# A change to a kernel

A Trainium2 kernel in Tile. Each change is traced through the code before it is run; then its result is given, and at the end why.

## The inputs

From the reference program:

~~~python
D_MODEL = 1024
BATCH = 1
SEQ = 2048
DEPTH = 1
D_MIX = D_MODEL
DN_WIDTH = D_MIX // 2
DN_HEADS = 4
DN_HEAD_DIM = DN_WIDTH // DN_HEADS
CONV_K = 4
DN_CHUNK = 64
SGU_WIDTH = D_MIX - DN_WIDTH
SGU_GROUPS = 4
SGU_GROUP_DIM = SGU_WIDTH // SGU_GROUPS
SGU_CHUNK = 128
IN_COLS = 4 * DN_WIDTH + 2 * DN_HEADS + 2 * SGU_WIDTH
MOE_GROUPS = 8
EXPERTS_PER_GROUP = 8
N_EXPERTS = MOE_GROUPS * EXPERTS_PER_GROUP
TOP_K = 2
D_EXPERT = D_MODEL // 2
MOE_BLOCK = 128
DEEPNORM_ALPHA = (2.0 * DEPTH) ** 0.25
DEEPNORM_BETA = (8.0 * DEPTH) ** -0.25
LN_EPS = 1e-5
RMS_EPS = 1e-6
kernel_name = "hybrid_deltanet_sgu_hmoe_deepnorm"
_first_inputs = setup_inputs
_narrow_inputs = setup_inputs
~~~

The reference program's inputs, by name, type and shape:

~~~text
x: float32 [1, 2048, 1024]
w_in: float32 [1, 1024, 3080]
conv_w: float32 [1, 4, 1536]
a_log: float32 [1, 4]
dt_bias: float32 [1, 4]
dn_norm_w: float32 [1, 128]
sgu_ln_g: float32 [1, 512]
sgu_ln_b: float32 [1, 512]
w_spatial: float32 [1, 4, 128, 128]
b_spatial: float32 [1, 4, 128]
w_out: float32 [1, 1024, 1024]
ln1_g: float32 [1, 1024]
ln1_b: float32 [1, 1024]
w_router_group: float32 [1, 1024, 8]
b_router_group: float32 [1, 8]
w_router_expert: float32 [1, 1024, 64]
b_router_expert: float32 [1, 64]
w_gate: float32 [1, 64, 1024, 512]
w_up: float32 [1, 64, 1024, 512]
w_down: float32 [1, 64, 512, 1024]
ln2_g: float32 [1, 1024]
ln2_b: float32 [1, 1024]
~~~

## The kernel

This version passes the check below. Parts that the changes do not touch are left out, as marked.

~~~python
import math
from contextlib import ExitStack
import numpy as np
import concourse.bass as bass
import concourse.tile as tile
from concourse import mybir
from concourse.masks import make_identity
F32 = mybir.dt.float32
FR = mybir.dt.float32r
BF = mybir.dt.bfloat16
I32 = mybir.dt.int32
U32 = mybir.dt.uint32
# ... lines 13 to 15 left out
PSUM = bass.MemoryType.PSUM
P = 128
D = 1024
S = 2048
NT = S // P
CH = 512
NCH = S // CH
TPC = CH // P
H = 4
KD = D // P
NE = 64
# ... lines 27 to 30 left out
NF = 4
NBIG = 5
RUN = (NE - NF - NBIG) // NBIG
BLOCKS = NF + NBIG * (RUN + 2)
# ... lines 35 to 41 left out
class Threads:
# ... lines 43 to 45 left out
    def add(self, gen, prio, delay=0):
        s = [prio, self.t + delay, gen, True]
        self.side.append(s)
        self.side.sort(key=lambda x: x[0])
        return s
    def step(self, s):
        r = next(s[2], None)
        if r is None:
            s[3] = False
            self.side.remove(s)
            return
        pe, lat = r
        self.t = max(self.t, s[1]) + pe
        s[1] = self.t + lat
    def ready(self):
        for s in self.side:
# ... lines 62 to 73 stand in the diff
    def finish(self, *streams):
        self.until(lambda: not any(s[3] for s in (streams or self.side)))
    def until(self, cond):
        while not cond():
            s = self.ready()
            if s is None:
                s = min(self.side, key=lambda x: x[1])
            self.step(s)
class K:
    def __init__(self, tc, ins, out, scr):
        self.tc, self.nc, self.i, self.out, self.scr = tc, tc.nc, ins, out, scr
    def split(self, hi, lo, src):
        nc = self.nc
        nc.scalar.activation(hi, src, AF.Copy)
        nc.vector.tensor_tensor(lo, src, hi.bitcast(F32), OP.subtract)
    def mm3(self, out, xh, xl, wh, wl, start, stop):
        nc = self.nc
        nc.tensor.matmul(out, xh, wh, start=start, stop=False)
        nc.tensor.matmul(out, xh, wl, start=False, stop=False)
        nc.tensor.matmul(out, xl, wh, start=False, stop=stop)
    def consts(self, pool):
# ... lines 95 to 101 left out
    def mixer(self, base, keep, moe_load):
        tc, nc, I = self.tc, self.nc, self.i
        ident = self.ident
        hb = [P, H, P]
        CB = 16
        NB = P // CB
# ... lines 108 to 110 left out
        right = ExitStack()
        left = ExitStack()
        def pool(ctx, name, bufs, side, space=None):
            kw = {"space": space} if space is not None else {}
            return ctx.enter_context(tc.tile_pool(name=name, bufs=bufs, side=side, reuse_waits="tile", **kw))
        fp = pool(right, "m_f", 4, "right")
        tp = pool(right, "m_t", 2, "right")
        sp = pool(right, "m_s", 2, "right")
        psall = ExitStack()
        psb = pool(psall, "m_pb", 4, "left", PSUM)
        psd = pool(psall, "m_pd", 4, "left", PSUM)
        cp = pool(left, "m_c", 1, "left")
        xp = pool(left, "m_x", 4, "left")
        wp = pool(left, "m_w", 2, "left")
        bp = pool(left, "m_b", 2, "left")
        def prefill():
            if prefills:
                dst, src = prefills.pop()
# ... lines 129 to 131 left out
        def rows(v):
            return bc(v.unsqueeze(2), hb)
        class Feed:
            def __init__(f, wp, pieces, parts, depth=2, ahead=2, width=WP):
                f.parts, f.width = parts, width
                f.wp, f.src, f.raw, f.out, f.depth, f.ahead = wp, list(pieces), [], [], depth, ahead
                f.next_load = f.next_split = f.next_get = 0
                f.limit = len(f.src)
            def load(f):
                while f.next_load < len(f.src) and f.next_load < f.next_split + f.depth:
                    ap, n, width, dst = f.src[f.next_load]
                    r = f.wp.tile([P, f.width], F32, tag="raw", bufs=f.depth, name="wr")
                    rv = r[:, :n * width].rearrange("p (k n) -> p k n", k=n)
                    nc.sync.dma_start(rv, ap)
                    f.raw.append(rv)
                    f.next_load += 1
            def split(f):
                ap, n, width, dst = f.src[f.next_split]
                if dst is None:
                    hi = f.wp.tile([P, f.width], FR, tag="hi", bufs=f.parts, name="whi")[:, :n * width].rearrange("p (k n) -> p k n", k=n)
                    lo = f.wp.tile([P, f.width], FR, tag="lo", bufs=f.parts, name="wlo")[:, :n * width].rearrange("p (k n) -> p k n", k=n)
                else:
                    hi, lo = dst()
                f.load()
                self.split(hi, lo, f.raw.pop(0))
                f.out.append((hi, lo))
                f.next_split += 1
                f.load()
            def get(f):
                f.next_get += 1
                while f.next_split < min(f.limit, f.next_get + f.ahead):
                    f.split()
                return f.out.pop(0)
        GV = [(0, 4), (4, 4)]
        def xtile():
            return (xp.tile([P, 2, CH], FR, tag="xh", name="xh"), xp.tile([P, 2, CH], FR, tag="xl", name="xl"))
        def pieces(c):
            xq = [(I["xT"][c, :, 2 * q:2 * q + 2, :], 2, CH, xtile) for q in range(4)]
            wv = [(I["w_v"][0, :, k:k + n, :], n, 260, None) for k, n in GV]
            pcs = [xq[0], wv[0], xq[1], xq[2], wv[1], xq[3]]
# ... lines 172 to 178 stand in the diff
        feed.split()
        ones = cp.tile([P, P], F32, name="ones")
        nc.vector.memset(ones, 1.0)
        tri = cp.tile([P, P], F32, name="tri")
        nc.gpsimd.affine_select(tri, ones, pattern=[[1, P]], compare_op=OP.is_ge, fill=0.0,
                                base=0, channel_multiplier=-1)
        gts = cp.tile([P, P], F32, name="gts")
        nc.gpsimd.affine_select(gts, ones, pattern=[[-1, P]], compare_op=OP.is_gt, fill=0.0,
                                base=0, channel_multiplier=1)
        convw = cp.tile([P, 12, 4], F32, name="convw")
        nc.sync.dma_start(convw, I["conv_w"])
        alog = cp.tile([P, H], F32, name="alog")
        nc.sync.dma_start(alog, I["a_log"].partition_broadcast(P))
        dtb = cp.tile([P, H], F32, name="dtb")
        nc.sync.dma_start(dtb, I["dt_b"].partition_broadcast(P))
        sgg = cp.tile([P, H], F32, name="sgg")
        nc.sync.dma_start(sgg, I["sgu_g"])
        sgb = cp.tile([P, H], F32, name="sgb")
        nc.sync.dma_start(sgb, I["sgu_b"])
        dnw = cp.tile([P, 1], F32, name="dnw")
        nc.sync.dma_start(dnw, I["dn_w"])
        wsT = cp.tile(hb, F32, name="wsT")
        nc.sync.dma_start(wsT, I["w_sp"])
        cst = cp.tile(hb, F32, name="cst")
        nc.sync.dma_start(cst.rearrange("p g t -> p (g t)"), I["b_sp"].partition_broadcast(P))
# ... lines 204 to 209 left out
        St = [sp.tile(hb, F32, name=f"S{z}", bufs=1) for z in range(2)]
        def setup():
            nc.gpsimd.affine_select(wsT, wsT, pattern=[[0, H], [1, P]], compare_op=OP.is_ge, fill=0.0,
                                    base=0, channel_multiplier=-1)
# ... lines 214 to 217 left out
            for b in (16, 32, 64):
                t = cp.tile([P, P], F32, name=f"blk{b}")
                tv = t.rearrange("p (a c) -> p a c", c=b)
                nc.gpsimd.affine_select(tv, ones.rearrange("p (a c) -> p a c", c=b),
                                        pattern=[[-b, P // b], [0, b]], compare_op=OP.is_ge,
                                        fill=0.0, base=0, channel_multiplier=1)
                nc.gpsimd.affine_select(tv, tv, pattern=[[b, P // b], [0, b]], compare_op=OP.is_ge,
                                        fill=0.0, base=b - 1, channel_multiplier=-1)
# ... lines 226 to 231 left out
            nc.gpsimd.affine_select(id16, bc(ones[:, 0:1].unsqueeze(2), [P, CB, CB]), pattern=[[1, CB], [-1, CB]],
                                    compare_op=OP.is_equal, fill=0.0, base=0, channel_multiplier=0)
            nc.scalar.activation(alog, alog, AF.Exp)
        def setup_cst():
            pr = psd.tile([P, 512], F32, tag="dn", name="prs")
            nc.tensor.matmul(pr, ones, wsT.rearrange("p g t -> p (g t)"), start=True, stop=True)
            for g in range(H):
                nc.vector.scalar_tensor_tensor(cst[:, g, :], pr[:, g * P:(g + 1) * P], sgb[:, g:g + 1], cst[:, g, :],
                                               OP.mult, OP.add)
        prefills = []
        tv = self.scr["tab"].rearrange("(p r) c -> p (r c)", p=P)
        for z in range(2):
            prefills.append((tv[:, z * 2048:(z + 1) * 2048], bc(fill.unsqueeze(1), [P, 4, 512])))
        def four(lhsT, rhs, name):
            p = psd.tile(hb, F32, tag="dn", name=name)
# ... lines 247 to 249 left out
        def tfour(src, name):
            p = psd.tile(hb, F32, tag="dn", name=name)
# ... lines 252 to 262 left out
        def xpiece(o, q):
            while len(o.xh) <= q:
                h, l = o.feed.get()
                o.xh.append(h), o.xl.append(l)
        def tokmajor(o, width, fin):
            ps = [psb.tile([P, 512], F32, tag="big", name="pz") for _ in range(TPC)]
            for k in range(KD):
                xpiece(o, k // 2)
                if k % 4 == 0:
                    hi, lo = o.feed.get()
                for t in range(TPC):
                    ts = slice(t * P, (t + 1) * P)
                    self.mm3(ps[t][:, :width], xsl(o.xh, k, ts), xsl(o.xl, k, ts), hi[:, k % 4, :], lo[:, k % 4, :],
                             k == 0, k == KD - 1)
                    yield 3 * width * 0.42
            for t in range(TPC):
                fin(t, ps[t])
        def chmajor(o, fin, last=False):
            hi, lo = o.feed.get()
            if o.late is not None:
                o.late()
                o.late = None
            ps = psb.tile([P, 512], F32, tag="big", name="pm")
            for k in range(KD):
                self.mm3(ps, hi[:, k, :], lo[:, k, :], xsl(o.xh, k, slice(0, CH)), xsl(o.xl, k, slice(0, CH)),
                         k == 0, k == KD - 1)
                yield 650
                if last and k in (2, 3, 5) and o.feed.next_split < len(o.feed.src):
                    o.feed.split()
            fin(ps)
        def conv(o, m, out):
            def fin(ps):
                pj = bp.tile([P, CH + 3], F32, tag="pj", name="pj")
                nc.gpsimd.tensor_copy(pj[:, :3], carry[:, m, :])
                nc.scalar.activation(pj[:, 3:], ps, AF.Copy)
                nc.scalar.activation(out, ps, AF.Copy, scale=convw[:, m, 3:4])
                nc.gpsimd.tensor_copy(carry[:, m, :], pj[:, CH:])
                for j in range(3):
                    nc.vector.scalar_tensor_tensor(out, pj[:, j:j + CH], convw[:, m, j:j + 1], out, OP.mult, OP.add)
                o.late = lambda: nc.scalar.activation(out, out, AF.Silu)
            return chmajor(o, fin)
        def start(c):
# ... lines 305 to 311 stand in the diff
                done(prev.vp)
            o.ba = sp.tile([P, TPC, 8], F32, tag="ba", name="ba", bufs=1)
            o.vg = [bp.tile([P, 512], F32, tag="kv", name="vg", bufs=5) for _ in range(TPC)]
            def fin0(t, ps):
                nc.vector.tensor_copy(o.ba[:, t, :], ps[:, :8])
                nc.scalar.activation(o.vg[t][:, :252], ps[:, 8:260], AF.Gelu_apprx_tanh)
            def fin1(t, ps):
                nc.scalar.activation(o.vg[t][:, 252:], ps[:, :260], AF.Gelu_apprx_tanh)
            def finu(h):
                return lambda ps: nc.scalar.activation(o.uT[:, h, :], ps, AF.Gelu_apprx_tanh)
# ... lines 322 to 326 left out
            if prev is not None:
# ... lines 328 to 334 left out
        def main_b(o, prev, side, done):
            before = [after(prev.sc)] if prev is not None else []
            ga = side(chain(*before, gates(o)), 2)
            ks = []
            for h in range(H):
                if h == 1:
                    done(o.gt)
                prefill()
                ks.append(bp.tile([P, CH], F32, tag="kv", name="kT", bufs=5))
                yield from conv(o, h, ks[h])
            before = [after(prev.sc)] if prev is not None else []
            kt = side(chain(*before, ktrans(o, ks)), 1, 6000)
            kp = side(chain(after(kt), after(ga), kprep(o)), 1, 6000)
            vs = []
# ... lines 349 to 354 stand in the diff
                yield from conv(o, 4 + h, v)
            o.vp = side(vprep(o, vs), 3, 6000)
            o.mrg = side(chain(after(kp), merge(o)), 1)
# ... lines 358 to 363 stand in the diff
                done(*prev.outs)
            o.zT = fp.tile([P, H, CH], F32, tag="zT", name="zT", bufs=1)
            def finz(h):
                def f(ps):
                    nc.scalar.activation(o.zT[:, h, :], ps, AF.Silu)
                    nc.vector.tensor_scalar(o.zT[:, h, :], o.zT[:, h, :], dnw, None, op0=OP.mult)
                return f
            for h in range(H):
                prefill()
                yield from chmajor(o, finz(h), h == H - 1)
        def gate_norm(o):
            o.mv, o.rs = [], []
            for t in range(TPC):
                mv = sp.tile([P, H, 2], F32, tag="mv", bufs=4, name="mv")
                for g in range(H):
                    st = sp.tile([P, 6], F32, tag="st", name="st")
                    nc.vector.bn_stats(st, o.vg[t][:, g * P:(g + 1) * P])
                    nc.vector.bn_aggr(mv[:, g, :], st)
                rs = sp.tile([P, H], F32, tag="rs", bufs=4, name="rs")
                nc.vector.tensor_scalar(rs, mv[:, :, 1], LN_EPS, None, op0=OP.add)
                self.rpow(rs, rs, H)
                o.mv.append(mv), o.rs.append(rs)
                yield 0, 1500
            for t in range(TPC):
                for g in range(H):
                    gs = slice(g * P, (g + 1) * P)
# ... lines 390 to 392 left out
        def gating(o):
            for t in range(TPC):
# ... lines 395 to 400 left out
                nc.sync.dma_start(self.scr["yT"][o.c, :, 4:8, t * P:(t + 1) * P], yt)
        def gates(o):
            ba = o.ba
            g3 = sp.tile(sh, F32, tag="g3", name="g3", bufs=1)
            ab = sp.tile(sh, F32, tag="gab", name="gab", bufs=1)
            mx = sp.tile(sh, F32, tag="gmx", name="gmx", bufs=1)
            be = sp.tile(sh, F32, tag="be", name="be", bufs=1)
            bsq = o.bsq = sp.tile(sh, F32, tag="bsq", name="bsq", bufs=1)
# ... lines 409 to 421 left out
            pg = psd.tile([P, 512], F32, tag="dn", name="pg")
# ... lines 423 to 425 left out
            o.eg = sp.tile([P, 3, TPC, H], F32, tag="eg", name="eg")
# ... lines 427 to 429 left out
            for t in range(TPC):
                gm = tp.tile(hb, F32, tag="ta", bufs=5, name="gm")
                nc.vector.tensor_tensor(gm, mask(tri), rows(g3[:, t, :]), OP.mult)
                gms.append(gm)
            yield 500, 1500
            for t in range(TPC):
# ... lines 436 to 439 left out
                nc.gpsimd.affine_select(d, d, pattern=[[0, H], [1, P]], compare_op=OP.is_ge, fill=0.0,
                                        base=0, channel_multiplier=-1)
# ... lines 442 to 489 left out
        def merge(o):
# ... lines 491 to 493 left out
            pr = sp.tile([P, CB, CB], F32, tag="pr", name="pr", bufs=1)
# ... lines 495 to 536 left out
            for t in range(0, TPC, 2):
# ... lines 538 to 555 left out
                for z in range(2):
                    T = fp.tile(hb, F32, tag="T", name="T")
# ... lines 558 to 567 left out
        def qprep(o):
# ... lines 569 to 576 left out
            o.rq2 = sp.tile([P, TPC, H], F32, tag="rq2", name="rq2")
            nc.vector.tensor_tensor(o.rq2, rq, rq, OP.mult)
        def attn(o):
            o.at = []
            for t in range(TPC):
                tsl = slice(t * P, (t + 1) * P)
                pa = four(lambda h: o.ktT[t][:, h, :], lambda h: o.qT[h][:, tsl], "pa")
                nc.vector.tensor_tensor(o.dec[t], pa, o.dec[t], OP.mult)
                o.at.append(o.dec[t])
                yield 870, 0
        def scan(o):
            o.outs = []
            SL = 3500
            def out(t, y, ro):
                nc.vector.tensor_tensor(ro, ro, o.rq[:, t, :], OP.mult)
                nc.vector.tensor_tensor(y, y, rows(ro), OP.mult)
# ... lines 593 to 597 left out
                nc.sync.dma_start(self.scr["yT"][o.c, :, 0:4, t * P:(t + 1) * P], yt)
            for t in range(TPC):
                tsl = slice(t * P, (t + 1) * P)
# ... lines 601 to 603 left out
                nc.vector.tensor_tensor(R, pp, rows(o.eg[:, 0, t, :]), OP.mult)
                nc.vector.tensor_tensor(R, o.vb[t], R, OP.subtract)
                po = four(lambda h: o.qT[h][:, tsl], lambda h: S0[:, h, :], "po")
                nc.gpsimd.tensor_tensor(o.kt[t], o.kt[t], rows(o.eg[:, 1, t, :]), OP.mult)
                yield 1740, SL
                y = tp.tile(hb, F32, tag="o", name="o")
                nc.vector.tensor_tensor(y, po, rows(o.eg[:, 0, t, :]), OP.mult)
# ... lines 611 to 620 left out
                ro = sp.tile([P, H], F32, tag="ro", name="ro")
# ... lines 622 to 625 left out
                o.outs.append(run.add(out(t, y, ro), 1, 5000))
                yield 1740, SL
        run = Threads()
# ... lines 629 to 631 left out
        for c in range(NCH):
            if prev is not None:
                prev.sc = run.add(chain(after(prev.mrg), after(prev.qp), attn(prev), scan(prev)), 0)
            run.main(main_a(o, prev, run.add, run.finish))
            run.main(main_b(o, prev, run.add, run.finish))
            prev, o = o, (start(c + 1) if c + 1 < NCH else None)
        run.finish(prev.mrg, prev.qp)
        run.finish()
        while prefills:
            prefill()
        left.close()
        cp2 = pool(base, "o_c", 1, "left")
        yp = pool(base, "o_y", 4, "left")
# ... lines 645 to 650 stand in the diff
        nc.sync.dma_start(b1, I["ln1_b"].partition_broadcast(P))
        wr = cp2.tile([P, KD, 72], F32, name="wr")
        nc.sync.dma_start(wr, I["w_r"])
        br = cp2.tile([P, 72], F32, name="br")
        nc.sync.dma_start(br, I["b_r"].partition_broadcast(P))
        io64 = cp2.tile([P, NE], F32, name="io64")
        nc.gpsimd.iota(io64, pattern=[[1, NE]], base=0, channel_multiplier=0, allow_small_or_imprecise_dtypes=True)
        rec = cp2.tile([P, NT, 2, 4], I32, name="rec")
        nc.gpsimd.iota(rec[:, :, :, 0], pattern=[[P, NT], [0, 2]], base=0, channel_multiplier=1)
        nc.gpsimd.iota(rec[:, :, :, 2], pattern=[[2 * P, NT], [1, 2]], base=0, channel_multiplier=2)
        for j in range(2):
            nc.vector.memset(rec[:, :, j, 3].bitcast(F32), ALPHA if j == 0 else 0.0)
        onesb = cp2.tile([P, P], BF, name="onesb")
        nc.vector.memset(onesb, 1.0)
        lts = cp2.tile([P, P], BF, name="lts")
        nc.gpsimd.affine_select(lts, onesb, pattern=[[1, P]], compare_op=OP.is_gt, fill=0.0,
                                base=0, channel_multiplier=-1)
# ... lines 668 to 691 stand in the diff
            o.xr, o.ln, o.done, yy = [], 0, 0, []
            o.st = sp2.tile([P, TPC, 2, 6], F32, tag="st", name="st2")
            def residual(t):
                rows_of.append((o, t))
                if len(rows_of) > NXR:
                    v, z = rows_of[-1 - NXR]
                    run.until(lambda: v.done > z)
                tt = c * TPC + t0 + t
                o.xr.append(bp2.tile([P, D], F32, tag="xr", bufs=NXR, name="xr"))
                nc.sync.dma_start(o.xr[t], I["x"][tt * P:(tt + 1) * P, :])
            for z in range(0, 2, halves):
                ps = [[psb.tile([P, 512], F32, tag="big", name="po2") for _ in range(halves)] for _ in range(nt)]
# ... lines 704 to 714 stand in the diff
                    for t in range(nt):
# ... lines 716 to 728 stand in the diff
                        nc.vector.scalar_tensor_tensor(o.xr[t][:, zz], o.xr[t][:, zz], ALPHA, ps[t][h], OP.mult, OP.add)
            side(norm(o), 1)
            bc = side(logits(o), 2, 19000)
            o.rt = side(chain(after(bc), *([after(o.before.rt)] if o.before is not None else []), route(o)), 3)
        def norm(o):
            c, t0, nt = o.unit
            mv = sp2.tile([P, TPC, 2], F32, tag="mv", name="mv2")
            rs = sp2.tile([P, 2, TPC], F32, tag="rs", name="rs2")
            for t in range(nt):
                for z in range(2):
                    if z == 1 or nt < TPC:
                        nc.vector.bn_stats(o.st[:, t, z, :], o.xr[t][:, z * 512:(z + 1) * 512])
                nc.vector.bn_aggr(mv[:, t, :], o.st[:, t])
            nc.vector.tensor_scalar(rs[:, 0, :nt], mv[:, :nt, 1], LN_EPS, None, op0=OP.add)
            self.rpow(rs[:, 0, :nt], rs[:, 0, :nt], nt)
            yield 0, 1000
            nc.vector.scalar_tensor_tensor(rs[:, 1, :nt], mv[:, :nt, 0], -1.0, rs[:, 0, :nt], OP.mult, OP.mult)
            for t in range(nt + 1):
                if t < nt:
# ... lines 748 to 754 left out
        def logits(o):
            c, t0, nt = o.unit
            t0 += c * TPC
            o.pl = psd.tile([P, TPC, 72], F32, tag="dn", name="pl")
            for t, xr in enumerate(o.xr):
                while o.ln <= t:
                    yield 0, 500
                hT = bp2.tile([P, KD, P], F32, tag="hT", name="hT")
# ... lines 763 to 766 left out
                nc.sync.dma_start(self.scr["h"][(t0 + t) * P:(t0 + t + 1) * P, :], xr)
                o.done = t + 1
                for k in range(KD):
                    nc.tensor.matmul(o.pl[:, t, :], hT[:, k, :], wr[:, k, :], start=k == 0, stop=k == KD - 1)
                yield 1000, 0
        def route(o):
            c, t0, nt = o.unit
            lg = sp2.tile([P, TPC, 72], F32, tag="lg", name="lg")[:, :nt]
            nc.vector.tensor_tensor(lg, o.pl[:, :nt], bc(br.unsqueeze(1), [P, nt, 72]), OP.add)
# ... lines 776 to 801 stand in the diff
                       allow_small_or_imprecise_dtypes=True)
        nc.gpsimd.iota(code[:, :, RUN:], pattern=[[1, NBIG], [0, 2]], base=1000, channel_multiplier=0,
                       allow_small_or_imprecise_dtypes=True)
        base = cp.tile(per, F32, name="pbase")
        nc.gpsimd.iota(base[:, :, :RUN + 1], pattern=[[0, NBIG], [0, RUN + 1]], base=0, channel_multiplier=NE,
                       allow_small_or_imprecise_dtypes=True)
        nc.gpsimd.iota(base[:, :, RUN + 1:], pattern=[[0, NBIG], [0, 1]], base=P * NE, channel_multiplier=NE,
                       allow_small_or_imprecise_dtypes=True)
        nc.gpsimd.iota(keep["rows"][:, :NF], pattern=[[1, NF]], base=0, channel_multiplier=NE)
        ecol = cp.tile([NE, P], BF, name="ecol")
        nc.gpsimd.iota(ecol, pattern=[[0, P]], base=0, channel_multiplier=1, allow_small_or_imprecise_dtypes=True)
        ep = cp.tile([NE, 1], F32, name="ep")
# ... lines 814 to 819 stand in the diff
        nc.tensor.matmul(pcc, eacc, onesb[:, 0:1], start=True, stop=True)
        key = cp.tile([P, NE], F32, name="pkey")
        nc.vector.scalar_tensor_tensor(key, pc, float(NE), io64, OP.mult, OP.subtract)
        top = cp.tile([P, 8], F32, name="ptop")
        nc.vector.max(top, key[:, NF:])
        kc = cp.tile([NE, 1], F32, name="kc")
        nc.vector.scalar_tensor_tensor(kc, pcc, float(NE), ep, OP.mult, OP.subtract)
        fl = cp.tile([NE, 2], F32, name="fl")
        nc.vector.tensor_scalar(fl[:, 1:2], kc, top[:NE, NBIG - 1:NBIG], None, op0=OP.is_ge)
        nc.vector.tensor_tensor(fl[:, 1:2], fl[:, 1:2], other, OP.mult)
        nc.vector.tensor_tensor(fl[:, 0:1], other, fl[:, 1:2], OP.subtract)
        flb = cp.tile([NE, 2], BF, name="flb")
        nc.vector.tensor_copy(flb, fl)
        pr = psd.tile([NE, 2], F32, tag="dn", name="prk")
        nc.tensor.matmul(pr, lts[:NE, :NE], flb, start=True, stop=True)
        rk = cp.tile([NE, 2], F32, name="rk")
        nc.vector.scalar_tensor_tensor(rk[:, 0:1], pr[:, 0:1], 1.0, fl[:, 0:1], OP.add, OP.mult)
        nc.vector.scalar_tensor_tensor(rk[:, 1:2], pr[:, 1:2], 1001.0, fl[:, 1:2], OP.add, OP.mult)
        cc = cp.tile([NE, 1], F32, name="cc")
        nc.vector.scalar_tensor_tensor(cc, rk[:, 0:1], -1.0, rk[:, 1:2], OP.add, OP.add)
        hit = cp.tile([NE, LB], BF, name="phit")
        flat = "p a b -> p (a b)"
        nc.vector.tensor_scalar(hit, code[:NE].rearrange(flat), cc, None, op0=OP.is_equal)
        pp = psd.tile([P, LB], F32, tag="dn", name="pperm")
        nc.tensor.matmul(pp, ecol, hit, start=True, stop=True)
        nc.vector.tensor_copy(keep["perm"], pp[0:1, :])
        nc.vector.tensor_tensor(keep["rows"][:, NF:], pp, base.rearrange(flat), OP.add)
        nb, ov = cp.tile([P, NE], I32, name="nb"), keep["ov"]
# ... lines 848 to 850 left out
        nc.vector.tensor_scalar(keep["big"], key, top[:, NBIG - 1:NBIG], None, op0=OP.is_ge)
        nc.vector.memset(keep["big"][:, :NF], 0.0)
        nc.vector.tensor_scalar(ov, ov, -1.0, None, op0=OP.add)
        nc.vector.tensor_tensor(ov, ov, keep["big"], OP.subtract)
# ... lines 855 to 857 left out
        nc.vector.tensor_copy(keep["n"], t)
    def route(self, t0, lg, sp, psd, io64, rec, onesb, lts, eacc, scat):
        tc, nc = self.tc, self.nc
        T = lg.shape[1]
        def s3(n, tag, dt=F32):
            return sp.tile([P, TPC, n], dt, tag=tag, name=tag)[:, :T]
# ... lines 864 to 871 left out
        nc.vector.tensor_tensor(oh, bc(io64[:, 0:8].unsqueeze(1), [P, T, 8]), bc(gf, [P, T, 8]), OP.is_equal)
# ... lines 873 to 942 left out
    def phase3(self, ctx, keep, gb):
        tc, nc, I = self.tc, self.nc, self.i
# ... lines 945 to 948 left out
        cp = ctx.enter_context(tc.tile_pool(name="p3c", bufs=1))
        wp = ctx.enter_context(tc.tile_pool(name="p3w", bufs=LEAD + 1))
        tp = ctx.enter_context(tc.tile_pool(name="p3t", bufs=2))
        ps_g = ctx.enter_context(tc.tile_pool(name="p3pg", bufs=4, space=PSUM))
        ps_d = ctx.enter_context(tc.tile_pool(name="p3pd", bufs=2, space=PSUM))
# ... lines 954 to 1008 left out
        def load1(i, k):
            if i < NF:
                return self.load1(i, k)
            r = self.rp.tile([P, D], F32, tag="raw", name="er")
            if i < BLOCKS:
                if k == 0:
                    expert[0] = nc.values_load(keep["perm"][0:1, i - NF:i - NF + 1], engines=[mybir.EngineType.SP],
                                               min_val=0, max_val=NE - 1)
                nc.sync.dma_start(r, I["w_e"][bass.ds(expert[0], 1), :, k, :].rearrange("a p n -> (a p) n"))
            else:
                nc.gpsimd.indirect_dma_start(out=r, out_offset=None, in_=we, in_offset=ioff(lists[0][:, i - BLOCKS, k:k + 1]),
                                             bounds_check=NE * P * 12 - 1, oob_is_err=False)
            return r
# ... lines 1022 to 1024 left out
        def run(lo, hi, ring):
            seg, todo = {}, []
# ... lines 1027 to 1036 left out
            def loads():
# ... lines 1038 to 1041 left out
            def split():
                if queue:
                    i, k = queue.pop(0)
                    hi_, lo_ = wp.tile([P, D], FR, tag="hi", name="ehi"), wp.tile([P, D], FR, tag="lo", name="elo")
                    self.split(hi_, lo_, seg[i].ws[k])
                    seg[i].parts.append((hi_, lo_))
                    if not seg[i].keeps:
                        held[0] -= 1
                    loads()
            def slots(g):
                if g is not None:
                    i = g.i
                    table(i, keep["rows"][:, i:i + 1] if i < BLOCKS else lists[0][:, i - BLOCKS, 12:13])
            def rows(g):
                if g is not None:
                    nc.gpsimd.indirect_dma_start(out=XG[g.i % NX], out_offset=None, in_=self.scr["h"],
                                                 in_offset=ioff(g.idx[:, 0:1]), bounds_check=S - 1, oob_is_err=False)
            def transp(g):
                if g is None:
                    return
                g.xh = tp.tile([P, KD, P], FR, tag="xh", name="exh")
                g.xl = tp.tile([P, KD, P], FR, tag="xl", name="exl")
                for z in range(2):
# ... lines 1065 to 1067 left out
                    zs = slice(4 * z, 4 * z + 4)
                    self.split(g.xh[:, zs, :], g.xl[:, zs, :], pt)
            def residual(g):
                if g is not None:
                    g.f = tp.tile([P, D], F32, tag="f", name="f", bufs=3)
                    nc.scalar.activation(g.f, XG[g.i % NX], AF.Identity, scale=g.idx[:, 3:4].bitcast(F32))
            def gate_up(g, k):
# ... lines 1075 to 1078 left out
                self.mm3(g.pg, g.xh[:, k, :], g.xl[:, k, :], hi_[:, :DE], lo_[:, :DE], k == 0, k == KD - 1)
                self.mm3(g.pu, g.xh[:, k, :], g.xl[:, k, :], hi_[:, DE:], lo_[:, DE:], k == 0, k == KD - 1)
# ... lines 1081 to 1084 left out
            def hidden_t(g):
                if g is None:
# ... lines 1087 to 1093 left out
            def down(g, z):
                if g is None:
                    return
                g.pd.append(ps_d.tile([P, 512], F32, tag="dn", name="epd"))
                for k in range(4):
                    nc.tensor.matmul(g.pd[z], g.hT[:, k, :], g.ws[8 + k][:, z * 512:(z + 1) * 512], start=k == 0, stop=k == 3)
                if z == 1 and not g.keeps:
                    held[0] -= 4
                    loads()
            def weigh(g, z):
                if g is None:
                    return
                zz = slice(z * 512, (z + 1) * 512)
                nc.vector.scalar_tensor_tensor(g.f[:, zz], g.pd[z], g.idx[:, 1:2].bitcast(F32), g.f[:, zz], OP.mult, OP.add)
                if z == 1:
                    ins = nc.gpsimd.indirect_dma_start(out=self.scr["y"], out_offset=ioff(g.idx[:, 2:3]), in_=g.f,
                                                       in_offset=None, bounds_check=2 * S - 1, oob_is_err=False)
                    ins = getattr(ins, "ins", ins)
                    for other in scatters:
                        tc.declare_no_dep(ins, other, reason="a row belongs to one slot")
                    scatters.append(ins)
# ... lines 1115 to 1122 stand in the diff
            for i in range(lo, hi + 1):
                g, before, nxt = (seg.get(j) for j in (i, i - 1, i + 1))
                for k in range(KD):
                    split()
                    if k == 0:
                        residual(g)
                    if k == 1:
                        slots(seg.get(i + 4))
                    if i == BLOCKS - 1 and k < 2:
                        nc.sync.dma_start(gb[k], I[("ln2_g", "ln2_b")[k]].partition_broadcast(P))
                    if k == 2:
                        hidden_t(before)
                        rows(seg.get(i + 2))
# ... lines 1136 to 1141 left out
                    if g is not None:
                        gate_up(g, k)
                if g is not None:
                    hidden(g)
        with tc.manual_schedule():
            run(0, BLOCKS, keep["ring"])
        reg = nc.alloc_registers("blocks")
        nc.regs_load(reg, keep["n"][0:1, 0:1])
        n = nc.snap(reg, min_val=0, max_val=32)
        with tc.If(n > 0):
            with tc.manual_schedule():
                scatters.clear()
                further()
                run(BLOCKS, BLOCKS + NU, {})
        with tc.If(n > NU):
            with tc.For_i(NU, n, 1):
                with tc.manual_schedule():
# ... lines 1159 to 1161 left out
                    run(BLOCKS, BLOCKS + 1, {})
                    nc.vector.tensor_copy(lists[1], lists[0])
                    nc.vector.tensor_copy(lists[0][:, :NL], lists[1][:, 1:])
    def norm2(self, ctx, g2, b2):
        tc, nc, I = self.tc, self.nc, self.i
        NB = 8
        yp = ctx.enter_context(tc.tile_pool(name="p4y", bufs=NB))
        sp = ctx.enter_context(tc.tile_pool(name="p4s", bufs=4))
        y = self.scr["y"].rearrange("(t j) d -> t j d", j=2)
        def load(t):
            f = yp.tile([P, 2, D], F32, tag="y", name="y4")
            nc.sync.dma_start(f, y[t * P:(t + 1) * P])
            return f
        def stats(t, f):
            o = f[:, 0, :]
            nc.vector.tensor_tensor(o, o, f[:, 1, :], OP.add)
            st, rs = sp.tile([P, 2, 6], F32, tag="st", name="st4"), sp.tile([P, 2], F32, tag="rs", name="rs4")
            for z in range(2):
                nc.vector.bn_stats(st[:, z, :], o[:, z * 512:(z + 1) * 512])
            mv = sp.tile([P, 2], F32, tag="mv", name="mv4")
# ... lines 1182 to 1193 left out
        with tc.manual_schedule():
            todo = [load(t) for t in range(NB)]
            work = []
            for t in range(NT + 2):
                if t < NT:
                    work.append(stats(t, todo.pop(0)))
                if 2 <= t:
                    store(*work[t - 2])
                    if t - 2 + NB < NT:
                        todo.append(load(t - 2 + NB))
                if 1 <= t <= NT:
                    apply(*work[t - 1])
    def run(self):
        tc = self.tc
        with ExitStack() as ctx:
            cp = ctx.enter_context(tc.tile_pool(name="base", bufs=1, side="left"))
            self.consts(cp)
            keep = {"perm": cp.tile([1, BLOCKS - NF], I32, name="perm"), "rows": cp.tile([P, BLOCKS], I32, name="rows"),
                    "ov": cp.tile([P, NE], F32, name="ov"), "big": cp.tile([P, NE], F32, name="big"),
                    "n": cp.tile([P, 1], I32, name="n")}
            ring = ExitStack()
            with ExitStack() as base:
                with tc.manual_schedule():
                    self.mixer(base, keep, lambda: self.ring(ring))
            with ExitStack() as c4:
                p4 = c4.enter_context(tc.tile_pool(name="p4c", bufs=1))
                gb = [p4.tile([P, D], F32, name=n) for n in ("g2", "b2")]
                with ExitStack() as c3:
                    self.phase3(c3, keep, gb)
                ring.close()
                self.norm2(c4, *gb)
    def ring(self, ctx):
        self.rp = ctx.enter_context(self.tc.tile_pool(name="p3r", bufs=NR, side="right", reuse_waits="tile"))
    def load1(self, i, k):
        r = self.rp.tile([P, D], F32, tag="raw", name="er")
        self.nc.sync.dma_start(r, self.i["w_e"][i, :, k, :])
        return r
def layout(inputs):
# ... lines 1232 to 1235 left out
    o["xT"] = x.T.reshape(KD, P, NCH, CH).transpose(2, 1, 0, 3)
    w = a["w_in"][0]
    order = np.r_[512:1024, 1024:1536, 0:512, 1536:2048, 2056:2568]
    o["w_q"] = w[:, order].reshape(KD, P, 20, P).transpose(2, 1, 0, 3)
    order = np.r_[2048:2056, 2568:3080]
    o["w_v"] = w[:, order].reshape(KD, P, 2, 260).transpose(2, 1, 0, 3)
# ... lines 1242 to 1247 left out
    o["w_out"] = a["w_out"][0].reshape(KD, P, D).transpose(1, 0, 2)
    for n in ("ln1_g", "ln1_b", "ln2_g", "ln2_b"):
        o[n] = a[n][0]
    o["w_r"] = np.concatenate([a["w_router_group"][0], a["w_router_expert"][0]], 1).reshape(KD, P, 72).transpose(1, 0, 2)
    o["b_r"] = np.concatenate([a["b_router_group"][0], a["b_router_expert"][0]])
    gu = np.concatenate([a["w_gate"][0], a["w_up"][0]], 2).reshape(NE, KD, P, D)
    dn = a["w_down"][0].reshape(NE, DE // P, P, D)
    o["w_e"] = np.concatenate([gu, dn], 1).transpose(0, 2, 1, 3)
    return {k: np.ascontiguousarray(v) for k, v in o.items()}
_IN_ORDER = ["x", "xT", "w_q", "w_v", "conv_w", "w_sp", "b_sp", "sgu_g", "sgu_b", "dn_w", "a_log", "dt_b", "w_out",
             "ln1_g", "ln1_b", "ln2_g", "ln2_b", "w_r", "b_r", "w_e"]
def kernel(**inputs):
    import concourse.bacc as _bacc
    from concourse.bass_utils import run_bass_kernel_spmd as _run
    arrays = layout(inputs)
    nc = _bacc.Bacc("TRN2", target_bir_lowering=False, num_devices=1)
    ins = {k: nc.dram_tensor("in_" + k, v.shape, F32, kind="ExternalInput").ap() for k, v in arrays.items()}
    out = nc.dram_tensor("out_0", (S, D), F32, kind="ExternalOutput").ap()
    with tile.TileContext(nc) as tc:
        scr = {"yT": tc.dram_tile([NCH, P, KD, CH], F32, name="scr_yT"),
# ... lines 1268 to 1273 stand in the diff
    return r.results[0]["out_0"].reshape(1, S, D)
~~~

## The check

Each version is built for the chip and then run in the instruction-level simulator with its race detector on. The run must end, and the outputs must be finite and agree with the reference within bounds. A version can fail by a data race, a semaphore race, a deadlock, NaN or inf, wrong values, a read of memory that it has not written, or a refusal by the build. The simulator fills memory that was never written with NaN and refuses most reads of bytes that still belong to an earlier tile. Tile gives a tile its slot at its first write; tiles of one tag take their slots in the order in which the code first writes them, while other ready work may be reordered; a deadlock over slots is found when the kernel is built.

## Change 1, to the kernel above

~~~diff
--- before.py
+++ after.py
@@ -62,12 +62,12 @@
             if s[1] <= self.t:
                 return s
         return None
-    def main(self, gen):
+    def main(self, gen, most=2):
         for pe in gen:
             self.t += pe
             s = self.ready()
             n = 0
-            while s is not None and n < 2:
+            while s is not None and n < most:
                 self.step(s)
                 n += 1
                 s = self.ready()
@@ -172,7 +172,13 @@
             pcs += [(I["w_v"][1, :, k:k + n, :], n, 260, None) for k, n in GV]
             pcs += [(I["w_q"][16 + h], KD, P, None) for h in range(H)]
             pcs += [(I["w_q"][m], KD, P, None) for m in range(16)]
+            for j in range(2):
+                pcs.insert(16 + 5 * j, (I["w_out"][:, 2 * c + j:2 * c + j + 1, :], 1, D, None))
             return pcs
+        def part_out(o, j):
+            hi, lo = o.feed.get()
+            nc.sync.dma_start(self.scr["w"][0][:, 2 * o.c + j, :], hi[:, 0, :].bitcast(F32))
+            nc.sync.dma_start(self.scr["w"][1][:, 2 * o.c + j, :], lo[:, 0, :].bitcast(F32))
         feed = Feed(wp, [p for c in range(NCH) for p in pieces(c)], 3)
         feed.load()
         feed.split()
@@ -305,7 +311,7 @@
             o = O()
             o.c = c
             o.xh, o.xl, o.late, o.feed = [], [], None, feed
-            feed.limit = (c + 1) * 28
+            feed.limit = (c + 1) * 30
             return o
         def main_a(o, prev, side, done):
             if prev is not None:
@@ -349,6 +355,8 @@
             for h in range(H):
                 if h == 1:
                     done(kt)
+                if h == 0:
+                    part_out(o, 0)
                 prefill()
                 v = bp.tile([P, CH], F32, tag="kv", name="vT", bufs=5)
                 vs.append(v)
@@ -358,6 +366,8 @@
             o.qT = [fp.tile([P, CH], F32, tag="qT", name="qT") for _ in range(H)]
             for h in range(H):
                 prefill()
+                if h == 0:
+                    part_out(o, 1)
                 yield from conv(o, 8 + h, o.qT[h])
             o.qp = side(qprep(o), 2, 6000)
             if prev is not None:
@@ -645,6 +655,8 @@
         wp2 = pool(base, "o_w", 2, "left")
         bp2 = pool(base, "o_b", 2, "left")
         sp2 = pool(base, "o_s", 1, "left")
+        kst = ExitStack()
+        wpool = pool(kst, "o_v", 1, "left")
         g1 = cp2.tile([P, D], F32, name="g1")
         nc.sync.dma_start(g1, I["ln1_g"].partition_broadcast(P))
         b1 = cp2.tile([P, D], F32, name="b1")
@@ -668,24 +680,35 @@
         eacc = cp2.tile([P, NE], BF, name="eacc")
         nc.vector.memset(eacc, 0.0)
         scat = []
+        plan = self.plan_consts(keep, cp2)
         def ytile(kp, n):
             return lambda: (yp.tile([P, 2, CH], FR, tag="yh", name="yh").rearrange("p a (b n) -> p (a b) n", n=n),
                             yp.tile([P, 2, CH], FR, tag="yl", name="yl").rearrange("p a (b n) -> p (a b) n", n=n))
-        units = [(c, 0, TPC) for c in range(NCH - 1)] + [(NCH - 1, t, 2) for t in range(0, TPC, 2)]
+        units = [(c, 0, TPC) for c in range(NCH - 1)] + [(NCH - 1, 0, 2), (NCH - 1, 2, 1), (NCH - 1, 3, 1)]
+        KEPT = NCH - 2
         pcs = []
         for c, t0, nt in units:
             kp = 1024 // (nt * P)
-            ysl = slice(t0 * P, (t0 + nt) * P)
-            y = [(self.scr["yT"][c, :, k:k + kp, ysl], kp, nt * P, ytile(kp, nt * P)) for k in range(0, KD, kp)]
-            if nt == TPC:
-                w = [(I["w_out"][:, k:k + 2, z * 512:(z + 1) * 512], 2, 512, None) for z in range(2) for k in range(0, KD, 2)]
-                pcs += [p for pr in zip(y, w) for p in pr] + w[4:]
-            else:
-                w = [(I["w_out"][:, k:k + 1, :], 1, D, None) for k in range(KD)]
-                pcs += [y[0]] + w[:kp] + [y[1]] + w[kp:]
-        feed = Feed(wp2, pcs, 2, ahead=1, width=1024)
+            pcs += [(self.scr["yT"][c, :, k:k + kp, t0 * P:(t0 + nt) * P], kp, nt * P, ytile(kp, nt * P)) for k in range(0, KD, kp)]
+        feed = Feed(wp2, pcs, 0, ahead=1, width=1024)
+        wq, kept = [], {}
+        def wload():
+            if not todo:
+                return
+            u, z, k = todo.pop(0)
+            q = [wpool.tile([P, 2, 512], FR, tag=f"w{j}{'' if u < KEPT else (z, k)}", bufs=3 if u < KEPT else 1, name=f"wo{j}") for j in range(2)]
+            for j in range(2):
+                nc.sync.dma_start(q[j].bitcast(F32), self.scr["w"][j][:, k:k + 2, z * 512:(z + 1) * 512])
+            if u == KEPT:
+                kept[z, k] = q
+            wq.append(q)
+        todo = [(u, z, k) for u in range(KEPT + 1) for z in range(2) for k in range(0, KD, 2)]
+        def wget():
+            q = wq.pop(0)
+            if todo and (todo[0][0] < KEPT or kept):
+                wload()
+            return q
         NXR, rows_of = 6, []
-        loads = []
         def main_c(o, side):
             c, t0, nt = o.unit
             kp, halves = 1024 // (nt * P), 1 if nt == TPC else 2
@@ -704,11 +727,10 @@
                 for k in range(KD):
                     if z == 0 and k % kp == 0:
                         yy.append(feed.get())
-                    if halves == 2 or k % 2 == 0:
-                        hi, lo = feed.get()
-                    if z == 0 and k < nt:
-                        if k < 2:
-                            residual(k)
+                    if k % 2 == 0:
+                        w = [kept[h, k] for h in range(2)] if halves == 2 else [wget()]
+                    if z == 0 and k < min(nt, 2):
+                        residual(k)
                     if z == 0 and k >= KD - 2:
                         for t in range(k - KD + 4, nt, 2):
                             residual(t)
@@ -716,13 +738,10 @@
                         ts = slice(t * P, (t + 1) * P)
                         yh, yl = (v[:, k % kp, ts] for v in yy[k // kp])
                         for h in range(halves):
-                            ws = (slice(None), 0, slice(h * 512, (h + 1) * 512)) if halves == 2 else (slice(None), k % 2)
-                            self.mm3(ps[t][h], yh, yl, hi[ws], lo[ws], k == 0, k == KD - 1)
+                            self.mm3(ps[t][h], yh, yl, w[h][0][:, k % 2, :], w[h][1][:, k % 2, :], k == 0, k == KD - 1)
                         yield 650 * halves
                     if z == 1 and k < nt:
                         nc.vector.bn_stats(o.st[:, k, 0, :], o.xr[k][:, :512])
-                    if loads:
-                        loads.pop(0)()
                 for t in range(nt):
                     for h in range(halves):
                         zz = slice((z + h) * 512, (z + h + 1) * 512)
@@ -776,26 +795,29 @@
             yield from self.route(c * TPC + t0, lg, sp2, psd, io64, rec, onesb, lts, eacc, scat)
         prev.sc = run.add(chain(attn(prev), scan(prev)), 0)
         before = None
+        for _ in range(2):
+            wload()
         for u, unit in enumerate(units):
             o = O()
             o.unit, o.before = unit, before
-            if u == 2:
+            if u == KEPT:
                 run.finish(prev.sc)
                 run.finish(*prev.outs)
+                kst.close()
                 right.close()
-                moe_load()
-                keep["ring"] = {i: [] for i in range(2)}
-                loads = [lambda i=i, k=k: keep["ring"][i].append(self.load1(i, k)) for i in range(2) for k in range(12)]
-            run.main(main_c(o, run.add))
+                wpool = pool(kst, "o_k", 1, "right")
+                for _ in range(2):
+                    wload()
+            run.main(main_c(o, run.add), 4)
             before = o
-        while loads:
-            loads.pop(0)()
+        kst.close()
+        moe_load()
+        keep["ring"] = {i: [self.load1(i, k) for k in range(12)] for i in range(2)}
         run.finish()
-        self.plan(keep, sp2, cp2, psd, io64, onesb, lts, eacc)
+        self.plan(keep, cp2, psd, plan, io64, onesb, lts, eacc)
         psall.close()
-    def plan(self, keep, sp, cp, psd, io64, onesb, lts, eacc):
+    def plan_consts(self, keep, cp):
         nc = self.nc
-        LB = BLOCKS - NF
         per = [P, NBIG, RUN + 2]
         code = cp.tile(per, F32, name="pcode")
         nc.gpsimd.iota(code[:, :, :RUN], pattern=[[RUN, NBIG], [1, RUN]], base=0, channel_multiplier=0,
@@ -814,6 +836,11 @@
         nc.gpsimd.iota(ep, pattern=[[0, 1]], base=0, channel_multiplier=1, allow_small_or_imprecise_dtypes=True)
         other = cp.tile([NE, 1], F32, name="other")
         nc.vector.tensor_scalar(other, ep, float(NF), None, op0=OP.is_ge)
+        return code, base, ecol, ep, other
+    def plan(self, keep, cp, psd, consts, io64, onesb, lts, eacc):
+        nc = self.nc
+        LB = BLOCKS - NF
+        code, base, ecol, ep, other = consts
         pc = psd.tile([P, NE], F32, tag="dn", name="pc")
         nc.tensor.matmul(pc, onesb, eacc, start=True, stop=True)
         pcc = psd.tile([NE, 1], F32, tag="dn", name="pcc")
@@ -1115,8 +1142,8 @@
             loads()
             for j in range(4):
                 slots(seg.get(lo + j))
-            for j in range(2):
-                rows(seg.get(lo + j))
+                if j < 2:
+                    rows(seg.get(lo + j))
             transp(seg[lo])
             for _ in range(LEAD):
                 split()
@@ -1268,6 +1295,7 @@
                "h": tc.dram_tile([S, D], F32, name="scr_h"),
                "y": tc.dram_tile([2 * S, D], F32, name="scr_y"),
                "blk": [tc.dram_tile([TPC * H, 8, 16, 16], F32, name=f"scr_blk{z}") for z in range(3)],
+               "w": [tc.dram_tile([P, KD, D], F32, name=f"scr_w{z}") for z in range(2)],
                "tab": tc.dram_tile([S * NE, 4], I32, name="scr_tab")}
         K(tc, ins, out, scr).run()
     r = _run(nc, [{"in_" + k: v for k, v in arrays.items()}], core_ids=[0])
~~~

### Trace

1. The hunks, in diff order.
 - `Threads.main` gains `most=2`. Only `main_c` passes 4.
 - `pieces(c)` inserts two `w_out` pieces, and `part_out` stores `hi` and `lo` to the new `scr["w"]`.
 - `feed.limit` goes from 28 to 30 per chunk.
 - `main_b` calls `part_out(o, 0)` before the first V conv and `part_out(o, 1)` before the first Q conv.
 - A new stack `kst` carries pool `o_v` on the left.
 - `plan_consts` is called early. The units become 4, 4, 4, 2, 1, 1 row tiles. The second Feed holds only y pieces (`parts` 0, `ahead=1`). `wload`/`wget` bring weights from `scr["w"]`.
 - `main_c` takes weights from `wget` or `kept`. The `loads` hook is gone.
 - At `u == KEPT` both `kst` and `right` close, and `o_k` opens on the right. The ring is loaded after all units.
 - `plan` is split in two. Phase 3 interleaves `rows` with `slots`. `scr["w"]` is declared.

2. First Feed, piece order. The old list is 6 + 2 + 4 + 16 = 28 entries. Index 16 follows the 12 leading entries and m = 0..3. After that insert, indices 17..20 are m = 4..7, and the second insert is at 21. `main_b` gets m = 0..3 for K, then `part_out(o, 0)` takes index 16. The V convs take 17..20, `part_out(o, 1)` takes 21, and m = 8 follows. `conv` returns a generator whose `get` runs at its first step, so it cannot overtake `part_out`. The total of 30 agrees with the new limit.

3. First Feed, slots. `hi` has 3 slots with `ahead=2`. Get number n returns piece n-1 (counting from 0) and has split up to n+1, so pieces n-1, n and n+1 are alive. If piece n-1 is a `w_out` piece, are its reads issued before piece n+2 needs the slot? `part_out` issues both DMAs directly after `get`, and the next `get` comes later. That closes it. The stores read through `.bitcast(F32)` into F32 DRAM, so no cast is asked of the sync queue; the Trainium skill's DMA page limits casting DMAs to GpSimd.

4. `scr["w"]` coverage. Column `2 * o.c + j` for c = 0..3 and j = 0, 1 gives 0..7, which is all of KD. Each store is [128, 1024] against `[:, 2c+j, :]`. Every write is issued in the mixer loop before the first `wload`. Both sides go through the same DRAM tiles.

5. Weight stream. `todo` has 3 × 2 × 4 = 24 entries, 16 of them with u < KEPT = 2. Two are loaded first. `wget` 1 pops item 0 and loads item 2, so three are alive against `bufs=3`. `wget` 2 pops item 1 and loads item 3 into the slot of item 0, whose matmuls at k = 0 and 1 are issued. `wget` 14 loads item 15. `wget` 15 and 16 see `todo[0][0] == 2` with `kept` empty and load nothing. At u = 2 two loads refill `wq`, and six `wget` calls load the rest under eight distinct key pairs. Units 3..5 find all of `kept`. `wpool` is rebound in the scope of `mixer`, so the closure sees `o_k`. This stream closes.

6. Space. `wp2` loses its four 4 KiB `hi`/`lo` slots and `o_v` adds 6 × 4 KiB, a net 8 KiB while the right pools are open. The right pools' contents are partly left out, so the total cannot be formed.

7. Second Feed, y pieces. `kp` is 2, 4 or 8 for nt = 4, 2 or 1, giving 4, 2 or 1 pieces of 1024 elements each. For nt = 1 the view is (a b) = 8 by n = 128, which fits. `parts` 0 is harmless since every piece has a `dst`. How many y tiles are alive at once? `yp = pool(base, "o_y", 4, "left")` is unchanged, so `yh` and `yl` have 4 slots each.

8. Unit 0 by hand. nt = 4, so `halves` = 1 and z runs 0 then 1. `yy.append(feed.get())` runs at z = 0, k = 0, 2, 4, 6.
 - k = 0: `next_get` = 1, pieces 0 and 1 are split.
 - k = 2: `next_get` = 2, piece 2 is split.
 - k = 4: `next_get` = 3, piece 3 is split. All four slots are in use.
 - k = 6: `next_get` = 4, and the loop `while f.next_split < min(f.limit, f.next_get + f.ahead)` sees 4 < min(16, 5). It splits piece 4, the first y piece of unit 1, into a fifth `yh` and a fifth `yl`.

9. Is piece 0 dead by then? The matmul operands are `yh, yl = (v[:, k % kp, ts] for v in yy[k // kp])`, and `yy` is filled only at z = 0. At z = 1, k = 0 and 1, `yy[0]` is read again, after the fifth tile's write in program order. In the old list the piece after y3 was a weight piece, and the next unit's y0 was split only at the last weight get, at z = 1, k = 6. Removing the weight pieces removed that distance.

10. Can the slot free up regardless? The region runs under `tc.manual_schedule()`, in written order. The ACT copy in `split` must wait for the release of piece 0's `yh`, which needs the PE matmuls of z = 1. The VectorE subtract of that split waits on the ACT result. Behind it on VectorE stand the z = 0 evacuations, `scalar_tensor_tensor(... ps[t][h] ...)`. The z = 1 `ps` tiles need those evacuations, because `psb` has 4 slots and z = 0 holds 4. Under `tc.manual_schedule()` each engine issues its instructions in the written order, so nothing passes the stuck subtract. The cycle is: ACT split → PE z = 1 → PSUM slot → VectorE evacuation → VectorE subtract → ACT split. It exists for the first unit on every schedule.

11. Could a side stream break it? Side steps only issue more instructions; none releases `yy[0]`, since only `main_c` reads it. `most=4` does not alter that.

12. Remaining places. Left pools close in stack order: `o_v` is on top, and `right` closes after `prev.sc` and `prev.outs` finish. `kst.close()` before `moe_load()` follows all `kept` reads. `plan_consts` writes the same tiles `plan` reads, and its inputs do not depend on routing. In phase 3, `rows(seg.get(lo + j))` follows `slots` for the same j, so `g.idx` has been requested first. None of these shows a fault.

13. Weighing. The space sum of step 6 is only an open possibility. The fifth y tile against four slots, with the first still to be read, is certain and is met when the build allots slots. The forecast is a deadlock over the `yh`/`yl` slots in unit 0 of the output projection.

Verdict before the run: it deadlocks (chance of passing: 4 in 100).

### Result

The version deadlocked.

~~~text
DeadlockException: Deadlock detected!
Tile yh_8021 (needed by I-8023, InstActivation from kernel.py::87) is waiting for a slot of tag 'yh' (without tag= or offset=, a tile's tag is its name) of pool 'o_y' (bufs=4); all of that tag's slots are held by yh_7820, yh_7830, yh_7915, yh_7971.
Tile wr_8025 (needed by I-8026, InstDMACopy from kernel.py::145) is waiting for a slot of tag 'raw' of pool 'o_w' (bufs=2); all of that tag's slots are held by wr_7919, wr_7975.
If the tiles on a line above must be live at the same time, raise bufs= for their tag or give some of them another tag.
  line 1293, in kernel: with tile.TileContext(nc) as tc:
~~~

## Trying a fix

Steps 8 to 10 found this: `yh_8021` is the fifth y tile, its I-8023 the ACT copy in `split`; `yh_7820`, `yh_7830`, `yh_7915` and `yh_7971` are unit 0's four. `wr_8025` waits behind that split. `ahead=0` removes the early split without spending space.

~~~diff
--- before.py
+++ after.py
@@ -691,5 +691,5 @@
             kp = 1024 // (nt * P)
             pcs += [(self.scr["yT"][c, :, k:k + kp, t0 * P:(t0 + nt) * P], kp, nt * P, ytile(kp, nt * P)) for k in range(0, KD, kp)]
-        feed = Feed(wp2, pcs, 0, ahead=1, width=1024)
+        feed = Feed(wp2, pcs, 0, ahead=0, width=1024)
         wq, kept = [], {}
         def wload():
~~~

With `ahead=0`, get number n splits only piece n-1, so unit 0 holds exactly four y tiles; piece 4 is split at unit 1's first get, after every z = 1 matmul of unit 0 is issued. Raw loads still run up to two pieces ahead and come no earlier than before. No space is added. The left-out space total and the untested `scr["w"]` and `o_k` paths remain as hidden risks, but moderate ones. Chance of passing: 80 in 100.

The patched version passed the check.

The run confirms that `ahead=0` ends the deadlock and that the slots, the space and the new weight stream pass the check; the patched version was not run on a chip. The patch cures the fault for the check. It gives up the look-ahead on every y piece: each is split at its own get. Another place to mend is `main_c`: in a full unit, one `feed.split()` after the z = 1 matmuls on `yy[0]` would again split the next unit's first piece ahead of its get; that was not run. A split after each of the four pieces would in unit 1 bring `next_split` to 12, and the raw loads, two pieces ahead, would be issued for chunk 3 of `scr["yT"]` before `run.finish(prev.sc)` and `run.finish(*prev.outs)` have made sure that the stores to it are issued.

## Why change 1 failed

The rule is in the code: a y tile stays live until z = 1 has read it, so with four slots and four pieces in a full unit, the next unit's first piece may be split only after the z = 1 matmuls on `yy[0]`.

Before the change, weight pieces in the same Feed delayed that split to the last weight get, at z = 1, k = 6, after piece 0's last read.

On a chip. The build stops while the instructions are being ordered, so no program exists and nothing reaches a chip.

The trace in hindsight. The forecast of a deadlock was right. Steps 8 and 9 decided it. The recount agrees: 12 + 2 + 1 + 1 = 16 pieces, and the old list has 12 per full unit, so its next y split came at get 12. Step 10's cycle rests on how `manual_schedule` keeps written order, which is not printed; the message names the slot, not that cycle. Step 6 left space open for want of printed lines; the patched version has the same pools and builds, which settles it. The streams of steps 2 to 5 and the phase 3 order of step 12 also stand unchanged in the patched version, which passed.

To carry over. When entries are taken out of a shared prefetch list, recount at each get which piece the look-ahead now splits, and check that against the tag's slots and the last read of the oldest piece, including a second pass over it.
